# A change to a kernel

A Trainium2 kernel in raw Bass. Each change is traced through the code before it is run; then its result is given, and at the end why.

## The inputs

From the reference program:

~~~python
D_MODEL = 1024
BATCH = 1
SEQ = 256
DEPTH = 2
HEAD_DIM = 64
MIX_WIDTH = D_MODEL
FOX_HEADS = MIX_WIDTH // (4 * HEAD_DIM)
MOBA_HEADS = MIX_WIDTH // (4 * HEAD_DIM)
RWKV_HEADS = MIX_WIDTH // (2 * HEAD_DIM)
FOX_WIDTH = FOX_HEADS * HEAD_DIM
MOBA_WIDTH = MOBA_HEADS * HEAD_DIM
RWKV_WIDTH = RWKV_HEADS * HEAD_DIM
RWKV_DECAY_LORA = 64
RWKV_ICLR_LORA = 64
RWKV_GATE_LORA = 160
RWKV_GN_EPS = 64e-5
FOX_IN = 3 * FOX_WIDTH + FOX_HEADS
MOBA_IN = 3 * MOBA_WIDTH
RWKV_IN = 3 * RWKV_WIDTH + RWKV_DECAY_LORA + RWKV_ICLR_LORA + RWKV_GATE_LORA
IN_WIDTH = FOX_IN + MOBA_IN + RWKV_IN
FOX_QBLOCK = 128
MOBA_BLOCK = 256
MOBA_TOPK = 3
MOBA_QCHUNK = 32
ROPE_THETA = 500000.0
ROPE_DIM = HEAD_DIM // 4
FFN_DIM = 2816
MEM_LEN = 256
XATTN_HEADS = 4
XATTN_HEAD_DIM = 128
XATTN_WIDTH = XATTN_HEADS * XATTN_HEAD_DIM
NORM_EPS = 1e-6
CONV_WIDTH = 512
CONV_KSIZE = 3
ATTN_HEADS = 8
ATTN_WIDTH = ATTN_HEADS * HEAD_DIM
IDX_HEADS = 8
IDX_DIM = 64
INDEX_TOPK = 256
Q_BLOCK = 128
def setup_inputs(seed=0):
    out = dict(first_inputs(seed))
    for name, value in second_inputs(seed + 1).items():
        if name != "x":
            out[name + "_2"] = value
    return out
def setup_inputs(seed=0):
    import zlib
    import numpy as np
    out = dict(_drawn_inputs(seed))
    spreads = {}
    factors = {'ffn1_norm': 2.978,
     'fox_q_gain': 8.0,
     'fox_k_gain': 8.0,
     'moba_q_gain': 8.0,
     'moba_k_gain': 8.0,
     'rwkv_k_k': 4.614,
     'rwkv_ln_w': 4.202,
     'rwkv_ln_b': 3.519,
     'xattn_norm': 8.0,
     'xattn_mem_norm': 8.0,
     'xattn_q_gain': 8.0,
     'xattn_k_gain': 8.0,
     'ffn2_norm': 3.615,
     'q_norm_g_2': 29.268,
     'k_norm_g_2': 32.713,
     'norm_g_2': 2.811,
     'pool_scale_2': 8.0}
    for name, (base, spread) in spreads.items():
        noise = np.random.default_rng([zlib.crc32(name.encode()), seed]).standard_normal(out[name].shape)
        drawn = base * np.exp(spread * noise) if base else spread * noise
        out[name] = __import__('jax').numpy.asarray(drawn.astype(out[name].dtype))
    for name, factor in factors.items():
        out[name] = (out[name] * factor).astype(out[name].dtype)
    return out
~~~

## The kernel

This version passes the check below. Parts that the changes do not touch are left out, as marked.

~~~python
import numpy as np
import concourse.bass as bass
from concourse import mybir
F32 = mybir.dt.float32
F32R = mybir.dt.float32r
BF16 = mybir.dt.bfloat16
I32 = mybir.dt.int32
ACT = mybir.ActivationFunctionType
ALU = mybir.AluOpType
AX = mybir.AxisListType.X
P = 128
S = 256
NT = S // P
D = 1024
# ... lines 15 to 19 left out
HD = 64
# ... lines 21 to 26 left out
UNITS2 = 4 * PG + 3 * 4 + 8
UNITS = DEPTH * (UNITS1 + UNITS2)
STREAM = UNITS + RING
assert UNITS1 % RING == 0 and UNITS2 % RING == 0
EPS = 1e-6
GN_EPS = 64e-5
# ... lines 33 to 42 stand in the diff
R_MU = 0
R_W0, R_A0, R_KK, R_KA, R_RK, R_LW, R_LB, R_GQ, R_GK = (ZR + 512 * i for i in range(9))
R_FB = ZR + 512 * 9
R_N = R_FB + 4
PW_NORM, PW_CONV, PW_N = 0, 8, 20
Q_GQ, Q_GK, Q_PS, Q_N = 0, 512, 1024, 1536
def constants():
# ... lines 50 to 55 left out
    c["ones64"] = np.concatenate([(s // 64 == 0), (s // 64 == 1)], 1)
    c["cum"] = np.concatenate([(s + P * k) <= np.arange(S)[None, :] for k in range(NT)], 1)
    i, j = s % 64, np.arange(64)[None, :]
    c["ident64"] = i == j
    c["mask4"] = np.concatenate([i < j, i <= j, i < j, i <= j], 1)
# ... lines 61 to 67 left out
    for g, w in enumerate((2, 4, 8, 16)):
# ... lines 69 to 95 left out
    def wait(self, *toks):
        for t in toks:
            if t is None:
                continue
            if isinstance(t, (list, tuple)):
                self.wait(*t)
            elif not isinstance(t.val, int):
                self.e.wait_ge(t.sem, t.val)
            elif self.seen.get(id(t.sem), 0) < t.val:
                self.seen[id(t.sem)] = t.val
                self.e.wait_ge(t.sem, t.val)
# ... lines 107 to 110 left out
class Program:
    def __init__(self, nc, a):
# ... lines 113 to 119 left out
        self.ev = {n: nc.alloc_semaphore(n) for n in
                   ("silu", "h_ready", "h_turned", "ht_hi", "ht_lo", "z_act", "z_dve")}
# ... lines 122 to 131 left out
        self.AHI, self.ALO = sb("a_hi", [P, 8, S], F32R), sb("a_lo", [P, 8, S], F32R)
# ... lines 133 to 139 left out
        self.top = 0
        self.PS = nc.alloc_psum_tensor("ps", [P, 8 * 512], F32)
# ... lines 142 to 147 left out
    def V(self, method, *args, after=(), **kw):
        self.dve.wait(self.last_v, *after)
        self.last_v = self.dve.done(method(*args, **kw))
        return self.last_v
    def A(self, out, in_, func, after=(), **kw):
        self.act.wait(*after)
        return self.act.done(self.act.e.activation(out, in_, func, **kw))
    def bank(self, b, n=512, nb=1):
        return self.PS[:, b * 512:b * 512 + (n if nb == 1 else nb * 512)]
    def mem(self, *shape):
        n = int(np.prod(shape))
        v = self.arena[:, self.top:self.top + n]
        self.top += n
        assert self.top <= self.arena_n, (self.top, self.arena_n)
# ... lines 162 to 168 left out
    def event(self, name, val):
        return Token(self.ev[name], val)
    def split_next(self):
        m = self.unit + AHEAD
        i = m % RING
        n = self.scope + m
        use = self.scope_use + m // RING
        self.act.e.wait_ge(self.s_load[i], use * 16 + 16)
        self.act.e.wait_ge(self.s_mm, n + 1)
        self.act.e.activation(self.whi[i][:, :, :], self.raw[i][:, :, :], ACT.Copy).then_inc(self.s_hi, 1)
# ... lines 179 to 192 stand in the diff
            mm(out, a_h, hi[:, kk, 0:w], start=start, stop=False, skip_group_check=True)
            mm(out, a_h, lo[:, kk, 0:w], start=False, stop=False, skip_group_check=True)
            last = mm(out, a_l, hi[:, kk, 0:w], start=False, stop=True, skip_group_check=True)
        last.then_inc(self.s_mm, 1)
        self.unit += 1
        return Token(self.s_mm, n + (RING + 1))
    def gemm(self, *args, **kw):
        return self.drain(self.gemm_steps(*args, **kw))
    def drain(self, steps):
        while True:
            try:
# ... lines 204 to 215 stand in the diff
        self.dve.wait(tok)
        t = self.dve.done(self.dve.e.tensor_scalar(out, ss, 1.0 / n, eps, ALU.mult, ALU.add))
        return self.power(out, t)
    def power(self, x, tok):
        self.pool.wait(tok)
        half = self.minus_half[:, 0:x.shape[1]]
        return self.pool.done(self.pool.e.tensor_tensor(x, x, half, ALU.pow))
    def turn(self, cols, banks, gain=None, kt0=0, ready=None):
        toks, left = [None] * kt0, {}
        for k, src in enumerate(cols):
            b = banks[k % len(banks)]
            self.pe.wait(ready[k] if isinstance(ready, list) else ready, left.get(b))
            for t in range(NT):
                ins = self.pe.e.transpose(self.bank(b)[:, t * P:(t + 1) * P], src[t], self.c("ident"))
            tp = self.pe.done(ins)
            self.act.wait(tp)
            ps = self.bank(b, S)
            scale = gain[:, k:k + 1] if gain is not None else 1.0
            th = self.act.done(self.act.e.activation(self.AHI[:, kt0 + k, :], ps, ACT.Copy, scale=scale))
            self.dve.wait(th)
            if gain is None:
                ins = self.dve.e.tensor_tensor(self.ALO[:, kt0 + k, :], ps, self.AHI[:, kt0 + k, :].bitcast(F32),
                                               ALU.subtract)
            else:
                ins = self.dve.e.scalar_tensor_tensor(self.ALO[:, kt0 + k, :], ps, scale,
                                                      self.AHI[:, kt0 + k, :].bitcast(F32), ALU.mult, ALU.subtract)
            left[b] = self.dve.done(ins)
            toks.append(left[b])
        return toks
    def norm_turn(self, src, gain, banks, halves, slot=0, junk=None):
        toks = self.turn([[src[:, t, k * P:(k + 1) * P] for t in range(NT)] for k in range(8)], banks, gain,
                         ready=[halves[k // 4] for k in range(8)])
        rs, ss = (self.SM[:, o:o + NT] for o in (72 + 4 * slot, 74 + 4 * slot))
        ta = None
        for t in range(NT):
            out = self.XN[:, t, :] if junk is None else junk
            ta = self.A(out, src[:, t, :], ACT.Square, after=[*halves, ta], accum_out=ss[:, t:t + 1])
# ... lines 253 to 255 left out
    def add_half(self, h, banks, scale, tok):
        self.dve.wait(tok)
        for t in range(NT):
            x = self.X[:, t, h * 512:(h + 1) * 512]
            ins = self.dve.e.scalar_tensor_tensor(x, self.bank(banks[t]), scale, x, ALU.mult, ALU.add)
        return self.dve.done(ins)
    def project(self, nk, toks, after=()):
        halves = []
        for h in range(2):
            tok = self.gemm([2 * h, 2 * h + 1], nk, toks=toks, after=after)
            halves.append(self.add_half(h, [2 * h, 2 * h + 1], 1.0, tok))
        return halves
    def ffn_in(self, j, toks=None):
        after = [] if toks else [self.event("h_ready", 2 * j)]
        for u in range(4):
            need = [toks[2 * u + 1]] if toks else []
            jobs = [(self.bank(4 + t), kk, 2 * u + kk, t, u == 0 and kk == 0) for kk in range(2) for t in range(NT)]
            tok = self.products(jobs, self.AHI, self.ALO, after=[*need, *(after if u == 0 else ())])
# ... lines 274 to 276 left out
        for t in range(NT):
            self.act.wait(tok)
            self.act.e.activation(self.SG[:, t, :], self.bank(4 + t, 256), ACT.Silu,
                                  scale=self.rs[0][t]).then_inc(self.ev["silu"], 1)
            self.dve.wait(self.event("silu", 2 * j + (t + 1)))
            self.dve.e.scalar_tensor_tensor(self.H[:, t, :], self.bank(4 + t)[:, 256:512], self.rs[0][t],
                                            self.SG[:, t, :], ALU.mult, ALU.mult).then_inc(self.ev["h_ready"], 1)
    def ffn_turn(self, j, first=False):
        self.pe.wait(self.event("h_ready", 2 * j + 2))
        if not first:
            self.pe.wait(self.event("ht_lo", 2 * j))
        for kk in range(2):
            for t in range(NT):
                ins = self.pe.e.transpose(self.bank(6 + kk)[:, t * P:(t + 1) * P],
                                          self.H[:, t, kk * P:(kk + 1) * P], self.c("ident"))
            ins.then_inc(self.ev["h_turned"], 1)
        for kk in range(2):
            self.act.wait(self.event("h_turned", 2 * j + (kk + 1)))
            self.act.e.activation(self.HHI[:, kk, :], self.bank(6 + kk, S), ACT.Copy).then_inc(self.ev["ht_hi"], 1)
            self.dve.wait(self.event("ht_hi", 2 * j + (kk + 1)))
            self.dve.e.tensor_tensor(self.HLO[:, kk, :], self.bank(6 + kk, S), self.HHI[:, kk, :].bitcast(F32),
                                     ALU.subtract).then_inc(self.ev["ht_lo"], 1)
    def ffn_out(self, j):
        toks = []
        for h in range(2):
            jobs = [(self.bank(2 * t + h), kk, kk, t, False) for kk in range(2) for t in range(NT)]
            toks.append(self.products(jobs, self.HHI, self.HLO,
                                      after=[self.event("ht_lo", 2 * j + 2)] if h == 0 else ()))
        return toks
    def loop(self, count, per, body):
        for e in self.engines:
            e.seen = {}
        outer, outer_use, n0, counts = self.scope, self.scope_use, self.unit, [e.n for e in self.engines]
        assert per % RING == 0
        with self.nc.Fori(0, count, engines=self.compute) as i:
            self.scope, self.scope_use = outer + i * per, outer_use + i * (per // RING)
            body(i)
            assert self.unit == n0 + per and counts == [e.n for e in self.engines]
        self.scope, self.scope_use, self.unit = outer, outer_use, n0 + count * per
        for e in self.engines:
            e.seen = {}
    def ffn(self, gain, jb, halves):
        toks = self.norm_turn(self.X, gain, [6, 7, 0, 1, 2, 3], halves)
# ... lines 320 to 324 left out
        self.ffn_turn(jb, first=jb == 0)
        def body(i):
            for u in range(2):
                j = i * 2 + (jb + 1 + u)
                self.ffn_in(j)
                self.ffn_out(j - 1)
                self.ffn_turn(j)
# ... lines 332 to 364 stand in the diff
            now = min(clocks, key=lambda c: (c[0], c[1]))
            try:
                now[0] += next(now[2]) * pace[now[1]]
            except StopIteration:
                clocks.remove(now)
    def head_norm(self, x, nh, hd, tmp, sm, ready, gain=None):
        e = self.dve
        e.wait(ready)
# ... lines 373 to 384 left out
    def rope(self, x, nh, half, cos, sin, tmp, ready):
        e = self.dve
        e.wait(ready)
        x1, x2 = x[:, :, 0:half], x[:, :, half:2 * half]
        cb, sb = (a.unsqueeze(1).to_broadcast([P, nh, half]) for a in (cos, sin))
# ... lines 390 to 392 left out
        e.e.tensor_tensor(v[:, 2], x2, cb, ALU.mult)
        t = e.done(e.e.tensor_tensor(x1, x1, cb, ALU.mult))
# ... lines 395 to 397 left out
    def turn_plain(self, dst, src, n, b, ready, gain=None, free=None, on=None):
        self.pe.wait(ready, free)
# ... lines 400 to 405 left out
        if e is self.act:
            return e.done(e.e.activation(dst, v, ACT.Copy, scale=gain if gain is not None else 1.0))
        if gain is not None:
            return e.done(e.e.tensor_scalar(dst, v, gain, None, ALU.mult))
        return e.done(e.e.tensor_copy(dst, v))
    def softmax_pv(self, nh, hd, SB, nk, v_of, out, PT, tok, free, banks_t, bank_o, res, small=32):
        dve, act, pe = self.dve, self.act, self.pe
        mx, sm = self.SM[:, small:small + nh], self.SM[:, small + 16:small + 16 + nh]
        dve.wait(tok)
# ... lines 415 to 425 left out
        nkt = nk // P
        per = 4
        todo = [(h, k) for h in range(nh) for k in range(nkt)]
        left, ready = {}, {}
        for g in range(0, len(todo), per):
            b = banks_t[(g // per) % len(banks_t)]
            part = todo[g:g + per]
            pe.wait(te[part[-1][0]], left.get(b), free)
            for n, (h, k) in enumerate(part):
# ... lines 435 to 438 left out
            dst = PT[:, g * P:(g + len(part)) * P]
            if e is act:
                left[b] = act.done(act.e.activation(dst, self.bank(b, len(part) * P), ACT.Copy))
            else:
                left[b] = dve.done(dve.e.tensor_copy(dst, self.bank(b, len(part) * P)))
            for h, k in part:
                ready[h, k] = left[b]
            yield 0.8
        for h in range(nh):
            for k in range(nkt):
                pe.wait(ready[h, k])
                n = todo.index((h, k))
                ins = pe.e.matmul(self.bank(bank_o)[:, h * hd:(h + 1) * hd], PT[:, n * P:(n + 1) * P], v_of(h, k),
# ... lines 452 to 459 left out
        res[:] = [self.last_v, tp]
        yield 0.8
    def load(self, name, dst, src):
        assert name not in self.loaded
        self.loaded[name] = True
        self.nc.scalar.dma_start(dst, src).then_inc(self.dma[name], 16)
        return Token(self.dma[name], self.layer_no * 16 + (self.dma_base[name] + 16))
    def attention(self, par, rows, t_z, banks):
        Z = self.Z
        act, pe = self.act, self.pe
        v = self.dve.e
        even, odd, bt = banks
        QT, KT, SB, PT = self.mem(2, S), self.mem(2, S), self.mem(4, S), self.mem(8 * P)
        for t_ in range(NT):
            self.last_v = yield from self.head_norm(Z[:, t_, ZQ:ZQ + 1024], 16, HD, SB.rearrange("p h k -> p (h k)"),
                                                    self.SM[:, 112:128], [self.last_v, t_z, par],
# ... lines 476 to 487 left out
        self.V(v.scalar_tensor_tensor, LF, f, 0.0, ab, ALU.min, ALU.subtract, after=[t])
# ... lines 489 to 508 left out
        free = None
        for fox in (True, False):
# ... lines 511 to 525 left out
            for qt in range(NT):
                nk = P * (qt + 1)
                qs = slice(qt * P, (qt + 1) * P)
                pe.wait(tq, t_lf, free, self.last_v)
# ... lines 530 to 544 left out
                for g in range(2):
                    ps = self.bank((even, odd)[g]).rearrange("p (s k) -> p s k", s=2)
                    dst = SB[:, g::2, :]
# ... lines 548 to 553 left out
                res = []
# ... lines 555 to 558 left out
    def rwkv(self, par, rows, lora, t_z, banks, base):
        Z, act, pe = self.Z, self.act, self.pe
        v = self.dve.e
        B0, B1, B2, B3, B4 = banks
        side_top, self.top = self.top, base
# ... lines 564 to 572 left out
        self.top = side_top
# ... lines 574 to 581 left out
        act.wait(t_z)
# ... lines 583 to 590 left out
        pool.wait(*shifted, par, t_z)
# ... lines 592 to 597 left out
        self.V(v.tensor_tensor, ZS, ZS, zt, ALU.subtract, after=[*shifted, par])
# ... lines 599 to 606 left out
        for t_ in range(NT):
# ... lines 608 to 708 left out
            ready = [self.last_v, self.last_v]
            xb, tb = (B1, B3), (B2, B4)
            for lv in range(1, 6):
                tx = []
                for g in range(2):
                    pe.wait(ready[g])
# ... lines 715 to 722 left out
                ready = []
# ... lines 724 to 784 left out
            later = self.group_norm(r, val, rows, GN, MU, sm3, bonus[t_], G[t_], [t_y, t_g])
        for _ in later:
            yield 1.5
    def group_norm(self, r, val, rows, tmp, MU, ss, bonus, gate, ready):
# ... lines 789 to 791 left out
        self.V(v.tensor_reduce, MU, h3(r), AX, ALU.add, after=ready)
# ... lines 793 to 802 left out
        self.V(v.tensor_tensor, h3(r), h3(r), bc(ss), ALU.mult, after=[t])
        yield
        self.V(v.tensor_tensor, r, r, rows[:, R_LW:R_LW + 512], ALU.mult)
        yield
        self.V(v.tensor_tensor, r, r, rows[:, R_LB:R_LB + 512], ALU.add)
# ... lines 808 to 811 left out
    def memory_kv(self, par, banks):
# ... lines 813 to 815 left out
        MEM = self.arena[:, self.top - 2048:self.top].rearrange("p (t d) -> p t d", t=NT)
        kt = self.KT.rearrange("p h k -> p (h k)")
# ... lines 818 to 821 left out
        toks = self.norm_turn(MEM, pv[:, PV_MEM:PV_MEM + 8], banks, [t_mem, t_mem], slot=1, junk=kt)
        rs = self.rs[1]
        yield 6
        b = banks[:2]
        tok = yield from self.gemm_steps(b, 8, toks=toks, after=[toks])
        t_k = [self.A(K[:, t, :], self.bank(b[t]), ACT.Copy, after=[tok, self.t_rs[1]], scale=rs[t])
               for t in range(NT)][-1]
        tok = yield from self.gemm_steps(b, 8, after=[t_k])
        self.t_v = [self.A(VV[:, t, :], self.bank(b[t]), ACT.Copy, after=[tok], scale=rs[t]) for t in range(NT)][-1]
        self.t_kt = []
        tmp, sm = self.Z[:, 0, ZK:ZK + 512], self.SM[:, 116:120]
        for t_ in range(NT):
            self.last_v = t = yield from self.head_norm(K[:, t_, :], 4, P, tmp, sm, [t_k, self.last_v])
            yield 1
            self.t_kt.append(self.turn_plain(self.KT[:, :, t_ * P:(t_ + 1) * P], K[:, t_, :], 4, banks[2], t,
                                             gain=pv[:, PV_XK:PV_XK + 1], free=self.t_kt[-1:]))
    def cross_attention(self, halves):
        mark = self.top
        pe, v, pv = self.pe, self.dve.e, self.PV
        Q = O = self.mem(NT, 512)
        QT = self.mem(4, S)
        buffers = [(self.mem(512), self.mem(4, S), self.mem(8 * P)) for _ in range(NT)]
        assert self.top <= mark + RWKV_WORDS
        toks = self.norm_turn(self.X, pv[:, PV_X:PV_X + 8], [4, 5, 6, 7], halves)
        tok = self.gemm([0, 1], 8, toks=toks)
        t_q = [self.A(Q[:, t, :], self.bank(t), ACT.Copy, after=[tok, self.t_rs[0]], scale=self.rs[0][t])
               for t in range(NT)]
        def tile(t):
            tmp, SB, PT = buffers[t]
            tn = yield from self.head_norm(Q[:, t, :], 4, P, tmp, self.SM[:, 4 * t:4 * t + 4],
                                           [t_q[t], *toks, self.last_v])
# ... lines 853 to 865 left out
            yield from self.softmax_pv(4, P, SB, S, lambda h, k: self.VV[:, k, h * P:(h + 1) * P], O[:, t, :], PT,
                                       ts, [self.t_v, ts], [2 + t, 4 + 2 * t], t, [], small=32 + 4 * t)
        self.weave(tile(0), tile(1))
        toks = self.turn([[O[:, t, k * P:(k + 1) * P] for t in range(NT)] for k in range(4)], [4, 5, 6, 7],
                         ready=self.last_v)
        self.top = mark
        return self.project(4, toks, after=[self.last_v])
    def block1(self):
        a = self.a
        self.top = 0
        self.XN, self.H, self.SG = self.mem(NT, D), self.mem(NT, 256), self.mem(NT, 256)
        rows, self.LORA, pv, self.Z = self.mem(R_N), self.mem(3, 512), self.mem(48), self.mem(NT, ZN)
        self.PV = pv
        fixed = self.top
# ... lines 880 to 889 stand in the diff
            self.t_turned = self.turn(sources(ZQ), [2], ready=(self.t_att, self.t_kt))
            yield 3
            yield from self.gemm_steps([0, 1], 4, toks=self.t_turned, after=[self.t_v])
        def layer(l):
            par = self.load("d_par", pv[:, 0:PV_N], a["pv1"][bass.ds(l, 1)].rearrange("a p n -> p (a n)"))
            t_rows = self.load("d_rows", rows, a["rows1"][bass.ds(l, 1)].rearrange("a b n -> (a b) n").to_broadcast(
                [P, R_N]))
# ... lines 897 to 903 stand in the diff
            rec = self.rwkv(t_rows, rows, lora, [*t_z, *toks], [3, 4, 5, 6, 7], fixed)
            self.weave(rec, side(par, t_rows, toks, fixed + RWKV_WORDS),
                       pace=(1.0, 1.25))
            self.gemm([2, 3], 4, toks=self.t_turned, after=[self.t_kt, self.t_turned])
            toks = self.turn(sources(0), [4, 5, 6, 7], kt0=4, ready=(self.t_rwkv,))
            halves = []
            for h in range(2):
                tok = self.gemm([2 * h, 2 * h + 1], 4, kt0=4, toks=toks, first=False)
                halves.append(self.add_half(h, [2 * h, 2 * h + 1], 1.0, tok))
            self.top = fixed
            halves = self.cross_attention(halves)
            self.ffn(pv[:, PV_FFN2:PV_FFN2 + 8], NJ, halves)
        self.layers(UNITS1, layer)
    def layers(self, per, layer):
# ... lines 918 to 921 left out
        assert hi - lo + 1 == len(sems)
        with self.nc.Fori(0, DEPTH, engines=self.compute) as l:
# ... lines 924 to 931 left out
            assert self.unit == per, (self.unit, per)
# ... lines 933 to 939 left out
    def block2(self):
# ... lines 941 to 943 left out
        self.top = 0
        self.XN = self.mem(NT, D)
        Pm, rows, PW, pv, band = self.mem(NT, PN), self.mem(Q_N), self.mem(4, P), self.mem(24), self.mem(4, NT, S)
        rest = self.top
        t_band = self.load_band(band)
        def col(t, name, n=512, skip=0):
            return Pm[:, t, PC[name] + skip:PC[name] + skip + n]
        def by_feature(t, name):
            return col(t, name, 1024).rearrange("p (k s) -> p k s", k=4)
        merged = [col(t, "mg", D) for t in range(NT)]
        ZT, BG, CV = by_feature(0, "cx"), by_feature(1, "cx"), by_feature(0, "cb")
        POT = col(1, "mg", 1024, 2 * D).rearrange("p (k s) -> p k s", k=4)
        def conv_and_pool(ready, par, t_rows, t_pw, b):
            left = None
            for g2 in range(2):
                pe.wait(ready["pu"], t_band, left)
                for g in range(2 * g2, 2 * g2 + 2):
                    for s in range(NT):
                        ins = pe.e.matmul(self.bank(b)[:, (g % 2) * S:(g % 2 + 1) * S],
                                          col(s, "pu")[:, g * P:(g + 1) * P], band[:, g, s, :], start=s == 0,
                                          stop=s == 1, skip_group_check=True)
                tp = pe.done(ins)
                left = self.A(POT[:, 2 * g2:2 * g2 + 2, :], self.bank(b).rearrange("p (k s) -> p k s", k=2), ACT.Copy,
                              after=[tp])
            yield 4
            for t in range(NT):
                pe.wait(left, t_pw)
                for g in range(4):
                    ins = pe.e.matmul(self.bank(b)[:, g * P:(g + 1) * P], POT[:, g, t * P:(t + 1) * P], PW[:, g, :],
                                      start=True, stop=True, skip_group_check=True)
                tp = pe.done(ins)
                left = self.V(v.tensor_tensor, col(t, "pu"), self.bank(b), rows[:, Q_PS:Q_PS + 512], ALU.mult,
                              after=[tp, t_rows, *ready["pg"]])
                self.t_pool = self.V(v.tensor_tensor, col(t, "pu"), col(t, "pu"), col(t, "pg"), ALU.mult)
                yield 1.5
            yield 0
            t_in = []
            for t in range(NT):
                self.V(v.tensor_tensor, col(t, "cc"), col(t, "cc"), col(t, "cx"), ALU.mult, after=[ready["cg"]])
                t_in = self.V(v.tensor_tensor, col(t, "cb"), col(t, "cb"), col(t, "cg"), ALU.mult)
            yield 2
            for dst, src in ((ZT, "cc"), (BG, "cb")):
                for t in range(NT):
                    left = self.turn_plain(dst[:, :, t * P:(t + 1) * P], col(t, src), 4, b, [t_in, left])
                    yield 1.5
            for k in range(4):
                w = [pv[:, PW_CONV + 3 * k + j:PW_CONV + 3 * k + j + 1] for j in range(3)]
                self.V(v.tensor_scalar, CV[:, k, :], ZT[:, k, :], w[2], None, ALU.mult, after=[left, par])
                for j in (1, 2):
                    y = CV[:, k, j:]
                    self.V(v.scalar_tensor_tensor, y, ZT[:, k, 0:S - j], w[2 - j], y, ALU.mult, ALU.add)
# ... lines 995 to 1011 stand in the diff
            left = ready["mg"]
            for h in range(2):
                tok = yield from self.gemm_steps([0, 1], 4, toks=[t1] * 4, after=[left])
# ... lines 1015 to 1022 stand in the diff
            self.t_side = left
        def layer(l):
            par = self.load("d_par", pv[:, 0:PW_N], a["pv2"][bass.ds(l, 1)].rearrange("a p n -> p (a n)"))
            t_rows = self.load("d_rows", rows, a["rows2"][bass.ds(l, 1)].rearrange("a b n -> (a b) n").to_broadcast(
# ... lines 1027 to 1048 stand in the diff
        v = self.dve.e
        for t in range(NT):
            g = col(t, "mg", 512, branch * D + h * 512)
            last = self.V(v.tensor_tensor, g, self.bank(banks[t]), g, ALU.mult, after=[tok])
            if branch:
                m = merged[t][:, h * 512:(h + 1) * 512]
                last = self.V(v.tensor_tensor, m, m, g, ALU.add)
        return last
    def load_band(self, band):
        self.nc.gpsimd.dma_start(band.rearrange("p g s t -> p (g s t)"), self.a["band"]).then_inc(self.s_tables, 16)
        return Token(self.s_tables, 32 + 16)
# ... lines 1060 to 1066 stand in the diff
        score, M2, SC = self.mem(S), self.mem(S), self.SM[:, 128:384]
        tmp = SB.rearrange("p a b -> p (a b)")
        IK2 = self.SM[:, 384:512]
        sm = self.SM[:, 0:16]
        cos, sin = (self.c(n).rearrange("p (t d) -> p t d", t=NT) for n in ("cos2", "sin2"))
        tq = []
        h8 = lambda x: x.rearrange("p (h d) -> p h d", h=8)
        for t in range(NT):
            t1 = self.rope(h8(col(t, "iq")), 8, 32, cos[:, t, :], sin[:, t, :], tmp, [self.last_v, t_p])
            self.last_v = t1
            yield 2
            tq.append(self.turn_plain(IQT[:, :, t * P:(t + 1) * P], col(t, "iq"), 4, s_banks[0], t1, free=tq[-1:]))
            ik = col(t, "ik", 64)
            t1 = self.rope(ik.unsqueeze(1), 1, 32, cos[:, t, :], sin[:, t, :], tmp, [self.last_v])
            self.last_v = t1
            for c in range(2):
                t1 = self.V(v.tensor_copy, IK2[:, c * 64:(c + 1) * 64], ik, after=tq)
            yield 1.5
            tq.append(self.turn_plain(IKT[:, t * P:(t + 1) * P].unsqueeze(1), IK2, 1, s_banks[1], t1))
        for t in range(NT):
            x = col(t, "q", 1024)
            t1 = yield from self.head_norm(x, 16, HD, tmp[:, 0:1024], sm, [self.last_v, t_rows],
                                           rows[:, Q_GQ:Q_GQ + 1024])
            t1 = self.rope(x.rearrange("p (h d) -> p h d", h=16), 16, 32, cos[:, t, :], sin[:, t, :], tmp,
                           [t1, self.last_v])
            self.last_v = t1
            yield 6
            for name, dst, b in (("q", QT, s_banks[2]), ("k", KT, s_banks[3])):
                tq.append(self.turn_plain(dst[:, :, t * P:(t + 1) * P], col(t, name), 4, b, t1, free=tq[-2:]))
            yield 1
        free = None
        last = t1
        def scores(A, B):
            pe.wait(tq, free, last)
            for h in range(8):
                bk, slot, po = s_banks[2 * (h // 4) + h % 2], (h // 2) % 2, HD * (h % 2)
                ins = pe.e.matmul(self.bank(bk)[:, slot * S:slot * S + nk], A[po:po + HD, h // 2, qs],
                                  B(h)[po:po + HD, 0:nk], start=True, stop=True, skip_group_check=True)
            return pe.done(ins)
        for qt in range(NT):
            nk = P * (qt + 1)
            qs = slice(qt * P, (qt + 1) * P)
            tp = scores(IQT, lambda h: IKT)
            yield 2
            act.wait(free, last)
            for n, bk in enumerate(s_banks):
                h0 = 4 * (n // 2) + n % 2
                t1 = self.A(SB[:, h0:h0 + 3:2, 0:nk], self.bank(bk).rearrange("p (s k) -> p s k", s=2)[:, :, 0:nk],
                            ACT.Relu, after=[tp], scale=HD ** -0.5)
            iw = col(qt, "iw", 8)
            sc = score[:, 0:nk]
            self.V(v.tensor_scalar, sc, SB[:, 0, 0:nk], iw[:, 0:1], None, ALU.mult, after=[t1])
            for h in range(1, 8):
                self.V(v.scalar_tensor_tensor, sc, SB[:, h, 0:nk], iw[:, h:h + 1], sc, ALU.mult, ALU.add)
            yield 4
            self.V(v.tensor_scalar, sc, sc, 8 ** -0.5, None, ALU.mult)
            self.V(v.tensor_tensor, sc[:, nk - P:nk], sc[:, nk - P:nk], self.c("causal"), ALU.add)
            top8 = self.SM[:, 104:112]
            work = [sc, SC[:, 0:nk]]
# ... lines 1126 to 1129 left out
            m2 = M2[:, 0:nk]
            self.V(v.tensor_scalar, m2, sc, -2e38, NEG, ALU.is_gt, ALU.mult)
            t_m = self.V(v.tensor_tensor, m2[:, nk - P:nk], m2[:, nk - P:nk], self.c("causal"), ALU.add)
            last = t1
            tp = scores(QT, lambda h: KT[:, h // 2, :])
            yield 2
            for n, bk in enumerate(s_banks):
                h0 = 4 * (n // 2) + n % 2
                t1 = self.V(v.scalar_tensor_tensor, SB[:, h0:h0 + 3:2, 0:nk],
                            self.bank(bk).rearrange("p (s k) -> p s k", s=2)[:, :, 0:nk], HD ** -0.5,
                            m2.unsqueeze(1).to_broadcast([P, 2, nk]), ALU.mult, ALU.add, after=[tp, t_m])
# ... lines 1141 to 1148 stand in the diff
        n = COFF["ident"][1]
        assert COFF["ident"][0] == 0
        nc.scalar.dma_start(self.C[:, 0:n], a["consts"][:, 0:n]).then_inc(self.s_start, 16)
        x = a["x"].rearrange("(t p) d -> p t d", p=P)
        nc.sync.dma_start(self.X[:, 0, :], x[:, 0, :]).then_inc(self.s_start, 16)
# ... lines 1154 to 1180 left out
        nc.vector.drain().then_inc(self.s_out, 1)
# ... lines 1182 to 1184 left out
def two_pi_parts():
    rest, parts = 2 * np.pi, []
    for bits in (2.0 ** 6, 2.0 ** 17):
        parts.append(float(np.floor(rest * bits) / bits))
        rest -= parts[-1]
    return parts + [float(np.float32(rest))]
TWO_PI = two_pi_parts()
PI_IN = float(np.nextafter(np.float32(np.pi), np.float32(0)))
def units(w, cols=None):
    k, n = w.shape
    pad = -n % 512
    if pad:
        w = np.concatenate([w, np.zeros((k, pad), w.dtype)], 1)
    return w.reshape(k // 256, 2, P, (n + pad) // 512, 512).transpose(3, 0, 2, 1, 4).reshape(-1, P, 1024)
def ffn_units(w_in, w_out):
    both = np.stack([w_in[:, :FFN].reshape(D, NJ, 256), w_in[:, FFN:].reshape(D, NJ, 256)], 2)
    both = both.reshape(4, 2, P, NJ, 512).transpose(3, 0, 2, 1, 4).reshape(NJ, 4, P, 1024)
    out = w_out.reshape(NJ, 2, P, 2, 512).transpose(0, 3, 2, 1, 4).reshape(NJ, 2, P, 1024)
    seq = [both[0]]
    for j in range(1, NJ):
        seq += [both[j], out[j - 1]]
    return np.concatenate(seq + [out[NJ - 1]])
def kernel(**inputs):
    import concourse.bacc as bacc
    from concourse.bass_utils import run_bass_kernel_spmd as run
    n = {k: np.asarray(v) for k, v in inputs.items()}
    seq, pv1, rows1, lora, pv2, rows2, poolw = [], [], [], [], [], [], []
    for l in range(DEPTH):
        w = n["mix_w_in"][l]
        f0, m0, r0 = 0, 772, 1540
        w = np.concatenate([w[:, r0:], w[:, 0:256], w[:, m0:m0 + 256], w[:, 256:512], w[:, m0 + 256:m0 + 512],
                            w[:, 512:768], w[:, m0 + 512:m0 + 768], w[:, 768:772]], 1)
        w_o = n["mix_w_out"][l]
        w_o = units(np.concatenate([w_o[:256], w_o[768:], w_o[256:768]]))
        seq += [ffn_units(n["ffn1_w_in"][l], n["ffn1_w_out"][l]), units(w), units(n["xattn_w_kv"][l]),
                w_o[[0, 1, 4, 5, 2, 3, 6, 7]], units(n["xattn_w_q"][l]), units(n["xattn_w_out"][l]),
                ffn_units(n["ffn2_w_in"][l], n["ffn2_w_out"][l])]
        pv1.append(np.concatenate([n[k][l].reshape(8, P).T for k in
# ... lines 1223 to 1225 left out
        rows1.append(np.concatenate([n["rwkv_mu"][l], n["rwkv_w0"][l], n["rwkv_a0"][l], n["rwkv_k_k"][l],
                                     n["rwkv_k_a"][l], n["rwkv_r_k"][l].reshape(-1), n["rwkv_ln_w"][l],
                                     n["rwkv_ln_b"][l], *four("fox_q_gain"), *four("moba_q_gain"),
                                     *four("fox_k_gain"), *four("moba_k_gain"), n["fox_f_bias"][l]])[None])
        g2 = n["rwkv_g2"][l]
        lora.append(np.stack([np.concatenate([n["rwkv_w2"][l], n["rwkv_a2"][l]]), g2[:P],
                              np.concatenate([g2[P:], np.zeros((P - 32, 512), g2.dtype)])]))
# ... lines 1233 to 1240 stand in the diff
                                   n["conv_w_2"][l].reshape(3, 4, P).transpose(2, 1, 0).reshape(P, 12)], 1))
        rows2.append(np.concatenate([np.tile(n["q_norm_g_2"][l], 8), np.tile(n["k_norm_g_2"][l], 8),
                                     n["pool_scale_2"][l]])[None])
        poolw.append(n["pool_w_2"][l])
    stream = np.concatenate(seq + [np.zeros((RING, P, 1024), np.float32)])
    assert stream.shape[0] == STREAM, (stream.shape, STREAM)
    arrays = {"stream": stream, "pv1": np.stack(pv1), "rows1": np.stack(rows1), "lora": np.stack(lora),
              "pv2": np.stack(pv2), "rows2": np.stack(rows2), "poolw": np.stack(poolw),
              "consts": np.concatenate([v for k, v in CONST.items() if k != "band"], 1), "band": CONST["band"],
# ... lines 1250 to 1258 left out
~~~

## The check

Each version is built for the chip and then run in the instruction-level simulator with its race detector on. The run must end, and the outputs must be finite and agree with the reference within bounds. A version can fail by a data race, a semaphore race, a deadlock, NaN or inf, wrong values, a read of memory that it has not written, or a refusal by the build. The simulator fills memory that was never written with NaN and refuses most reads of bytes that still belong to an earlier tile. The race detector takes semaphore waits and drains, with what follows from them, as order. Queue order serves between TensorE's matmuls and transposes, except in the row-tile case below; on another engine it does not order a compute instruction's write after an earlier compute instruction's read, whatever the distance. It also counts as data races, when nothing orders them, two engines on one PSUM bank and 32-partition quadrant, reads included; two matmuls from different row tiles of one tiling mode into one bank and quadrant; and two Pool instructions in which different Q7 cores both read or both write the same 16 partitions, the cores being counted from each operand's start partition. A wait on an engine's compute instruction covers its earlier compute instructions. Most reads of SBUF or PSUM bytes last written under another tensor's name are refused, padding included.

## Change 1, to the kernel above

~~~diff
--- before.py
+++ after.py
@@ -33,10 +33,10 @@
 NEG = -1e30
 TAKEN = -3e38
 ZQ, ZK, ZV, ZF, ZN = ZR, ZR + 512, ZR + 1024, ZR + 1536, ZR + 1540
-PC = {n: 512 * i for i, n in enumerate(["q", "k", "v", "iq", "ik"])}
+PC = {n: 512 * i for i, n in enumerate(["pu", "q", "k", "v", "iq", "ik"])}
 PC["iw"] = PC["ik"] + 64
 P2 = PC["iw"] + 8
-PC.update({n: P2 + 512 * i for i, n in enumerate(["pu", "pg", "cb", "cc", "cx", "cg", "ag", "mg"])})
+PC.update({n: P2 + 512 * i for i, n in enumerate(["pg", "cb", "cc", "cx", "cg", "ag", "mg"])})
 PN = PC["mg"] + 3 * D
 RWKV_WORDS = 2560 + 3 * 512 + 2048 + 2 * 512
 PV_FFN1, PV_MIX, PV_X, PV_MEM, PV_FFN2, PV_XQ, PV_XK, PV_N = 0, 8, 16, 24, 32, 40, 41, 42
@@ -179,14 +179,16 @@
         self.dve.e.wait_ge(self.s_hi, n + 1)
         self.dve.e.tensor_tensor(self.wlo[i][:, :, :], self.raw[i][:, :, :], self.whi[i][:, :, :].bitcast(F32),
                                  ALU.subtract).then_inc(self.s_lo, 1)
-    def products(self, jobs, ahi, alo, after=()):
+    def products(self, jobs, ahi, alo, after=(), late=()):
         self.split_next()
         i = self.unit % RING
         n = self.scope + self.unit
         self.pe.wait(*after)
         self.pe.e.wait_ge(self.s_lo, n + (RING + 1))
         hi, lo = self.whi[i], self.wlo[i]
-        for out, kk, kt, t, start in jobs:
+        for n_job, (out, kk, kt, t, start) in enumerate(jobs):
+            if n_job == 1:
+                self.pe.wait(*late)
             w = out.shape[1]
             a_h, a_l = ahi[:, kt, t * P:(t + 1) * P], alo[:, kt, t * P:(t + 1) * P]
             mm = self.pe.e.matmul
@@ -204,12 +206,13 @@
                 next(steps)
             except StopIteration as end:
                 return end.value
-    def gemm_steps(self, banks, nk, kt0=0, width=512, toks=None, after=(), first=True):
+    def gemm_steps(self, banks, nk, kt0=0, width=512, toks=None, after=(), first=True, late=()):
         for u in range(nk // 2):
             need = [toks[kt0 + 2 * u + 1]] if toks else []
             jobs = [(self.bank(banks[t], width), kk, kt0 + 2 * u + kk, t, first and u == 0 and kk == 0)
                     for kk in range(2) for t in range(NT)]
-            tok = self.products(jobs, self.AHI, self.ALO, after=[*need, *(after if u == 0 else ())])
+            tok = self.products(jobs, self.AHI, self.ALO, after=[*need, *(after if u == 0 else ())],
+                                late=late if u == 0 else ())
             yield 2.6
         return tok
     def rstd(self, out, ss, n, eps, tok):
@@ -332,33 +335,42 @@
         self.loop((NJ - 1) // 2, 12, body)
         toks = self.ffn_out(jb + NJ - 1)
         return [self.add_half(h, [h, 2 + h], 0.5, toks[h]) for h in range(2)]
-    def column_group(self, dst, g, col, width, banks, before, toks=(), func=None):
-        tok = yield from self.gemm_steps(
-            banks, 8, width=width, after=[*toks, self.event("z_act", before + 2), self.event("z_dve", before + 2)])
+    def column_group(self, dst, g, col, width, banks, after, late=(), toks=None, func=None):
+        tok = yield from self.gemm_steps(banks, 8, width=width, toks=toks, after=after, late=late)
         cols = slice(col, col + width) if isinstance(col, int) else bass.ds(col, width)
         self.act.wait(tok)
         self.act.e.activation(dst[:, 0, cols], self.bank(banks[0], width), func or ACT.Copy,
                               scale=self.rs[0][0]).then_inc(self.ev["z_act"], 1)
         if func is None:
-            self.dve.wait(tok)
+            self.dve.wait(tok, self.event("z_dve", g + 2))
             self.dve.e.tensor_scalar(dst[:, 1, cols], self.bank(banks[1], width), self.rs[0][1], None,
                                      ALU.mult).then_inc(self.ev["z_dve"], 1)
         else:
+            self.act.wait(self.event("z_dve", g + 2))
             self.act.e.activation(dst[:, 1, cols], self.bank(banks[1], width), func,
                                   scale=self.rs[0][1]).then_inc(self.ev["z_dve"], 1)
         return [self.event("z_act", g + 3), self.event("z_dve", g + 3)]
-    def column_loop(self, dst, count, toks):
+    def column_start(self, dst, toks, ready):
         for e, n in ((self.act, "z_act"), (self.dve, "z_dve")):
             e.e.sem_inc(self.ev[n], 2)
-        self.pe.wait(toks)
         self.act.wait(self.t_rs[0])
         self.dve.wait(self.t_rs[0])
+        self.drain(self.column_group(dst, 0, 0, 512, [2, 3], [ready], toks=toks))
+        self.pe.wait(toks)
         def body(i):
             for u in range(2):
-                g = i * 2 + u
-                self.drain(self.column_group(dst, g, g * 512, 512, [2 * u, 2 * u + 1], g - 1))
-        self.loop(count, 8, body)
-        return [self.event("z_act", 2 * count + 2), self.event("z_dve", 2 * count + 2)]
+                g = i * 2 + (u + 1)
+                after = [self.event("z_act", g + 1), self.event("z_dve", g + 1)]
+                self.drain(self.column_group(dst, g, g * 512, 512, [2 * u, 2 * u + 1], after))
+        self.loop(2, 8, body)
+        return [self.event("z_act", 5 + 2), self.event("z_dve", 5 + 2)]
+    def column_rest(self, dst, g, col, width, first=False, func=None):
+        banks = [(2 * g + t) % 3 for t in range(NT)]
+        if first:
+            after, late = [self.event("z_act", g + 2), self.event("z_dve", g + 2)], ()
+        else:
+            after, late = [self.event("z_dve", g + 1)], [self.event("z_act", g + 2)]
+        return self.column_group(dst, g, col, width, banks, after, late, func=func)
     def weave(self, *threads, pace=(1.0, 1.0)):
         clocks = [[0.0, n, t] for n, t in enumerate(threads)]
         while clocks:
@@ -880,10 +892,8 @@
         def sources(first):
             return [[self.Z[:, t, first + k * P:first + (k + 1) * P] for t in range(NT)] for k in range(4)]
         def side(par, t_rows, toks, mark):
-            widths = [512, 512, ZN - 6 * 512]
-            for n, w in enumerate(widths):
-                g = 4 + n
-                t_z = yield from self.column_group(self.Z, g, 512 * g, w, [0, 1], g)
+            for g, w in ((5, 512), (6, ZN - 6 * 512)):
+                t_z = yield from self.column_rest(self.Z, g, 512 * g, w, first=g == 5)
             yield from self.attention(t_rows, rows, t_z, [0, 1, 2])
             self.top = mark
             yield from self.memory_kv(par, [0, 1, 2])
@@ -897,7 +907,7 @@
             lora = self.load("d_lora", self.LORA, a["lora"][bass.ds(l, 1)].rearrange("a k p n -> p (a k) n"))
             halves = self.ffn(pv[:, PV_FFN1:PV_FFN1 + 8], 0, [par, par])
             toks = self.norm_turn(self.X, pv[:, PV_MIX:PV_MIX + 8], [4, 5, 6, 7], halves)
-            t_z = self.column_loop(self.Z, 2, [*halves, *toks])
+            t_z = self.column_start(self.Z, toks, halves)
             for e in self.engines:
                 e.wait(Token(self.s_tables, 32))
             self.top = fixed + RWKV_WORDS
@@ -995,17 +1005,16 @@
             self.t_conv = self.V(v.tensor_tensor, CV, CV, BG, ALU.mult)
             self.t_branch = left
             yield 3
-        def side(toks, par, t_rows, t_pw):
+        def side(t_pu, par, t_rows, t_pw):
             silu = {"pg", "cg", "ag"}
-            ready = {}
-            extras = conv_and_pool(ready, par, t_rows, t_pw, 2)
-            names = ["pu", "pg", "cb", "cc", "cx", "cg", "ag"] + ["mg"] * 6
+            ready = {"pu": t_pu}
+            extras = conv_and_pool(ready, par, t_rows, t_pw, 3)
+            names = ["pg", "cb", "cc", "cx", "cg", "ag"] + ["mg"] * 6
             for n, name in enumerate(names):
-                g = 5 + n
+                g = 6 + n
                 func = ACT.Silu if name in silu else ACT.Sigmoid if name == "mg" else None
-                ready[name] = yield from self.column_group(Pm, g, P2 + 512 * n, 512, [0, 1], g, func=func)
-                if n:
-                    yield next(extras, 0)
+                ready[name] = yield from self.column_rest(Pm, g, P2 + 512 * n, 512, func=func)
+                yield next(extras, 0)
             t1 = self.A(self.AHI[:, 0:4, :], CV, ACT.Copy, after=[self.t_conv, *ready["mg"]])
             t1 = self.V(v.tensor_tensor, self.ALO[:, 0:4, :], CV, self.AHI[:, 0:4, :].bitcast(F32), ALU.subtract,
                         after=[t1])
@@ -1015,8 +1024,14 @@
                 left = self.merge(merged, col, 0, h, [0, 1], tok)
                 yield 0
             toks = self.turn([[col(t, "pu")[:, k * P:(k + 1) * P] for t in range(NT)] for k in range(4)],
-                             [2], kt0=4, ready=(self.t_pool, self.t_branch))
+                             [3], kt0=4, ready=(self.t_pool, self.t_branch))
             yield 3
+            assert self.t_sparse
+            for t in range(NT):
+                t1 = self.V(v.tensor_tensor, col(t, "q"), col(t, "q"), col(t, "ag"), ALU.mult,
+                            after=[self.t_sparse, ready["ag"]])
+            self.t_turned = self.turn([[col(t, "q")[:, k * P:(k + 1) * P] for t in range(NT)] for k in range(4)],
+                                      [6, 7], ready=t1)
             for h in range(2):
                 tok = yield from self.gemm_steps([0, 1], 4, kt0=4, toks=toks, after=[left])
                 left = self.merge(merged, col, 2, h, [0, 1], tok)
@@ -1027,22 +1042,18 @@
                 [P, Q_N]))
             t_pw = self.load("d_lora", PW, a["poolw"][bass.ds(l, 1)].rearrange("a g p n -> p (a g) n"))
             toks = self.norm_turn(self.X, pv[:, PW_NORM:PW_NORM + 8], [4, 5, 6, 7], [par, par])
-            self.column_loop(Pm, 2, toks)
-            t_q = self.drain(self.column_group(Pm, 4, PC["ik"], 72, [0, 1], 4))
-            self.top = rest
-            self.weave(self.sparse_attention(Pm, col, rows, t_rows, [*t_q, *toks], [3, 4, 5, 6, 7]),
-                       side(toks, par, t_rows, t_pw), pace=(1.8, 1.0))
-            for t in range(NT):
-                t1 = self.V(v.tensor_tensor, col(t, "q"), col(t, "q"), col(t, "ag"), ALU.mult, after=[self.t_side])
-            toks = self.turn([[col(t, "q")[:, k * P:(k + 1) * P] for t in range(NT)] for k in range(4)],
-                             [4, 5, 6, 7], ready=t1)
+            t_pu = self.column_start(Pm, toks, par)
+            t_q = self.drain(self.column_rest(Pm, 5, PC["ik"], 72, first=True))
+            self.top, self.t_sparse = rest, None
+            self.weave(self.sparse_attention(Pm, col, rows, t_rows, [*t_q, *toks], [4, 5, 6, 7]),
+                       side(t_pu, par, t_rows, t_pw), pace=(1.8, 1.0))
             ready = []
             for h in range(2):
-                banks = [2 * h, 2 * h + 1]
-                tok = self.gemm(banks, 4, toks=toks, after=[t1])
+                banks = [2 + 2 * h, 3 + 2 * h]
+                tok = self.gemm(banks, 4, toks=self.t_turned, after=[self.t_turned])
                 ready += [self.merge(merged, col, 1, h, banks, tok)] * 4
-            toks = self.turn([[merged[t][:, k * P:(k + 1) * P] for t in range(NT)] for k in range(8)], [4, 5, 6, 7],
-                             ready=ready)
+            toks = self.turn([[merged[t][:, k * P:(k + 1) * P] for t in range(NT)] for k in range(8)],
+                             [6, 7, 6, 7, 4, 5, 4, 5], ready=ready)
             self.project(8, toks, after=[ready[-1]])
         self.layers(UNITS2, layer)
     def merge(self, merged, col, branch, h, banks, tok):
@@ -1060,7 +1071,7 @@
     def sparse_attention(self, Pm, col, rows, t_rows, t_p, banks):
         dve, act, pe = self.dve, self.act, self.pe
         v = self.dve.e
-        bt, s_banks = banks[0], banks[1:]
+        s_banks = banks
         xn = self.XN.rearrange("p a b -> p (a b)")
         QT, KT = (xn[:, i * 1024:(i + 1) * 1024].rearrange("p (h k) -> p h k", h=4) for i in range(2))
         IQT, IKT, SB, PT = self.mem(4, S), self.mem(S), self.mem(8, S), self.mem(16 * P)
@@ -1141,8 +1152,9 @@
             yield 2
             res = []
             yield from self.softmax_pv(8, HD, SB[:, :, 0:nk], nk, lambda h, k: col(k, "v")[:, h * HD:(h + 1) * HD],
-                                       col(qt, "q"), PT, t1, [free, t1], [bt, *s_banks[1:]], s_banks[0], res)
+                                       col(qt, "q"), PT, t1, [free, t1], s_banks[1:], s_banks[0], res)
             last, free = res
+        self.t_sparse = last
     def build(self):
         nc, a = self.nc, self.a
         self.POS = nc.alloc_sbuf_tensor("positions", [P, NT], I32)[:, :]
@@ -1233,8 +1245,9 @@
     for l in range(DEPTH):
         w = n["w_in_2"][l]
         q0, i0, p0, c0 = 2048, 4608, 4680, 0
-        rest = np.concatenate([w[:, p0:p0 + 1024], w[:, c0:q0], w[:, q0 + 1536:q0 + 2048], w[:, p0 + 1024:]], 1)
-        seq += [units(np.concatenate([w[:, q0:q0 + 1536], w[:, i0 - 512:i0]], 1)), units(w[:, i0:p0]), units(rest),
+        rest = np.concatenate([w[:, p0 + 512:p0 + 1024], w[:, c0:q0], w[:, q0 + 1536:q0 + 2048], w[:, p0 + 1024:]], 1)
+        start = np.concatenate([w[:, p0:p0 + 512], w[:, q0:q0 + 1536], w[:, i0 - 512:i0]], 1)
+        seq += [units(start), units(w[:, i0:p0]), units(rest),
                 units(n["w_out_conv_2"][l]), units(n["w_out_pool_2"][l]), units(n["w_out_attn_2"][l]),
                 units(n["w_o_2"][l])]
         pv2.append(np.concatenate([n["norm_g_2"][l].reshape(8, P).T,
~~~

### Trace

1. The hunks, in order.
   - `PC`: "pu" moves to column 0, and `P2` follows.
   - `products`/`gemm_steps`: new `late` waits before job 1.
   - `column_group`: `after`/`late`/`toks` arguments, plus an added wait on `z_dve` in both branches.
   - `column_start`: group 0 outside the loop on banks 2,3, then groups 1 to 4 in the loop.
   - `column_rest`: banks rotate over 0,1,2.
   - Block 1 `side`: groups 5 and 6.
   - Block 2 `side`: pool/conv on bank 3, twelve names, the "q" by "ag" product and its turn moved inside, with an assert.
   - Block 2 tail: banks 2,3 / 4,5, then the turn on 6,7,6,7,4,5,4,5.
   - `sparse_attention`: bank 3 dropped, `t_sparse` set.
   - Host: weight columns reordered.

2. Columns. pu=0, q=512, k=1024, v=1536, iq=2048, ik=2560, iw=2624, P2=2632. pg sits at P2, followed by cb, cc, cx, cg, ag and mg. PN keeps its value. `column_start` writes 0..2559 = pu,q,k,v,iq; the 72-wide group writes ik and iw; name n goes to P2+512n. The q/k, cx/cg and cb/cc pairs stay adjacent. Host `start` is 512+1536+512 = 2560 wide in that order. `rest` is 512+2048+512+3072 = 6144 = 12 groups, in name order. Groups total 1+4+1+12 = 18, against 4+1+13 = 18 before. Block 1 has 5+2 = 7, against 4+3. The unit asserts hold, as does `per % RING` with 8.

3. Event counts. The engines add 2 first, so after group g each event is g+3. Group 0 takes banks 2,3. Loop i=0: g=1 on 0,1 waits 2; g=2 on 2,3 waits 3, meaning group 0 is done. i=1: g=3 on 0,1 waits 4 (group 1 done); g=4 on 2,3 waits 5 (group 2 done). The returned value 7 is group 4. The loop body calls no `done`, so `counts` holds.

4. Could group 0 start before banks 2,3 or its operands are free? It waits on `ready` and, in unit u, `toks[2u+1]`. That token is DVE's ALO write, which itself waited for ACT's AHI write. In block 1 the halves are awaited, covering `add_half`. In block 2 `par` is only a DMA, but `toks[1]` is a DVE token and covers the earlier DVE reads of banks 2,3 by `add_half`. The 4 to 7 transposes use other banks. Group 1 on banks 0,1 comes after the same waits.

5. Rotation. g=5: banks 1,2. g=6: 0,1. g=7: 2,0. g=8: 1,2. g=17: 1,2.
   - g=5 (`first`) waits both events at 7, so groups 3 and 4 are out of banks 0 to 3.
   - g=6: bank 0 is already free; bank 1 was group 5's tile 0, read by ACT, and late z_act>=8 covers it.
   - g=7: bank 2 was group 5's tile 1, z_dve>=8 covers it; bank 0 was group 6's tile 0, late z_act>=9 covers it.
   - g=17: bank 1 was group 15's tile 1 (banks 0,1), z_dve>=18; bank 2 was group 16's tile 0 (banks 2,0), z_act>=19.
   
   Jobs run kk outer, t inner, so job 0 touches tile 0's bank and job 1 is the first to touch the second bank. The wait stands exactly before it.

6. Is z_dve raced, since DVE and ACT both increment it and PE no longer waits for the whole previous group? cx (DVE) then cg (ACT): ACT waits z_dve>=g+2 before its tile 1 activation. ag (ACT) follows the same way. DVE after pg (ACT) waits `event("z_dve", g + 2)`. Each increment is ordered after the previous one, and group 0 waits 2, after the `sem_inc`. No wait can be met by the wrong increment.

7. Deadlock from those waits? ACT's tile activations of g-1 are issued before the split made in group g's first unit, and need only PE's finished gemm g-1. The z_dve waits point at instructions issued earlier. No cycle appears.

8. `conv_and_pool` on bank 3. Its last user is group 4 tile 1, read by DVE; `ready["pu"]` = both events at 7 is awaited by PE. Extras still advance first after pg, so each `ready[...]` lookup exists. POT lies in tile 1's mg third branch; its last PE read precedes those mg gemms, whose token ACT awaits. Conv gemm on 0,1 waits `ready["mg"]` at 20, which frees banks 0 to 2.

9. Sparse. `s_banks` = 4..7; transposes use 5,6,7 and output uses 4. For qt=1 there are four groups: 5,6,7,5; `left.get(b)` guards the reuse. The scores in those banks are read before `t1`, on which the exponentials depend. No other thread uses 4 to 7 in that time.

10. The moved product and turn. DVE waits `t_sparse` and `ready["ag"]`; the turn waits t1 on banks 6,7, whose evacuations PE had already awaited before the PV matmuls. It overwrites AHI/ALO 0..3, read by the conv gemm: ACT waits for a PE transpose behind those matmuls, and the Trainium skill's TensorE page says matmuls complete in program order. The pool operands at 4..7 are untouched.

11. `assert self.t_sparse` needs sparse to have been fully traced. Side reaches it at 12·10.4 + 18 (extras) + 10.4 + 3 = 156.2. Sparse must total at most 156.2/1.8 = 86.7. Printed yields: 7 + 14 + 20 + softmax 6.4 = 47.4. The rest lies in left-out lines of `head_norm`, the top-k rounds and softmax, so about 39 of allowance is unchecked. Printed lines show no failure, yet this stays a build risk.

12. Tail. The attention gemm on 2,3 then 4,5: bank 2's last reader is group 17 (event 20 seen); bank 3's is the pool turn, whose tokens 5 and 7 PE waited on. Banks 4,5 are covered through `t_turned`, behind `t_sparse`. Final turn: 6,7 are freed by `t_turned`; k=4.. on 4,5 waits `ready[4]`, the DVE merge of h=1. AHI reuse is ordered by the transposes behind the gemms. `project` waits the last merge.

13. Block 1. Groups 5,6 write columns 2560 and 3072, as required. Attention waits event 9, covering banks 0 to 2. rwkv uses 3 to 7 with `t_z` at 7, covering bank 3's DVE read; its first PE waits are left out.

14. No fault follows from printed lines. The riskiest new access is group g's second bank, closed by the `late` wait on z_act>=g+2 before job 1. The unproved point is the weave assert. The forecast is a pass.

Verdict before the run: it passes the check (chance of passing: 82 in 100).

### Result

The version passed the check.

## Why change 1 passed

A near version failed with a data race:

~~~text
PsumBankConflict: PSUM bank conflict (core 0): Activation READ(ps) and the earlier PE WRITE(ps) both use PSUM bank 0, partitions 0-31, and nothing orders them: the earlier instruction is PE instruction #7929 and engine Activation is only synchronized with PE instructions through #7912.
Prior Instruction I-8149 :  PE Matmult out=[dt.float32@ps_set:[[4096, 128], [1, 512]]] in=[dt.float32r@whi1_set:[[1024, 128], [1, 512]], dt.float32r@a_lo_set+512:[[2048, 128], [1, 128]]] start_tensor_calc=False stop_tensor_calc=True tile_size=(128, 128) tile_position=(0, 0) 
[cut]
~~~

From that version to this one:

~~~diff
--- before.py
+++ after.py
@@ -1053,6 +1053,6 @@
                 tok = self.gemm(banks, 4, toks=self.t_turned, after=[self.t_turned])
                 ready += [self.merge(merged, col, 1, h, banks, tok)] * 4
-            toks = self.turn([[merged[t][:, k * P:(k + 1) * P] for t in range(NT)] for k in range(8)], [6, 7, 0, 1],
-                             ready=ready)
+            toks = self.turn([[merged[t][:, k * P:(k + 1) * P] for t in range(NT)] for k in range(8)],
+                             [6, 7, 6, 7, 4, 5, 4, 5], ready=ready)
             self.project(8, toks, after=[ready[-1]])
         self.layers(UNITS2, layer)
~~~

The easiest place to break is the hand-over from the last `turn` of block 2 to `project`. `project` starts with `gemm([0, 1], ...)`. Apart from the `s_lo` wait for its split weights, its unit 0 waits only for `toks[1]` and `ready[-1]`, and unit 1 adds `toks[3]`. Neither covers the reads of the transposes for k=4 to 7.

The near version turned on `[6, 7, 0, 1]`, so k=6 lay in bank 0. Its message names a PE write to bank 0 from `a_lo_set+512`, which is operand 2, t=0, the third matmul of unit 1's first job. Counting matmuls and transposes back from #7929 gives 2 more matmuls of that job, 12 of unit 0 and 2 transposes of k=7. The last transpose of k=6 is then #7912, exactly where Activation's synchronization ends. The read is therefore very likely the `ACT.Copy` for k=6.

The passing line `[6, 7, 6, 7, 4, 5, 4, 5]` keeps every transpose out of banks 0 to 3, which `project` writes. The order inside the list matters too: k=4 is the first to use bank 4 and waits for `ready[4]`, the h=1 merge that reads banks 4 and 5. The deciding rule is in the message and the stated check: two engines on one PSUM bank and quadrant need an order. The Trainium skill's PSUM page also calls this a hardware collision.

The trace in hindsight. Steps 5 and 6 close the bank rotation and the shared event, and their numbers recount. Step 12 decides the tail but only in part: it checks when banks 4 to 7 become free for the last `turn`, yet of the next gemm it says only "`project` waits the last merge". It does not compare `project`'s banks 0 to 3 with the transposes still being read, which is where the near version failed. Step 11 rested on left-out yields; the pass shows that `assert self.t_sparse` held, so sparse attention was traced in time. Step 13 left rwkv's first PE waits open; the pass shows no race there in the simulator."}

To carry over. When a change picks new PSUM banks for a series of transposes, compare them with the banks that the following gemm writes: if its first units wait only for early operands, later transposes may still be being read.
